# A change to a kernel

A Trainium2 kernel in raw Bass. Each change is traced through the code before it is run; then its result is given, and at the end why.

## The inputs

From the reference program:

~~~python
D_MODEL = 1024
BATCH = 1
SEQ = 512
DEPTH = 2
CTX_LEN = 256
GRID_W = 64
HEAD_DIM = 64
ROPE_BASE = 10000.0
EPS = 1e-6
NEG_INF = -1e30
GDN_HEADS = D_MODEL // 128
GDN_DIM = 64
GDN_CHUNK = 64
SHORT_CONV = 3
DIFF_HEADS = D_MODEL // 256
DIFF_DIM = 64
DIFF_VDIM = 2 * DIFF_DIM
Q_BLOCK = 128
SWA_HEADS = D_MODEL // 128
SWA_KV_HEADS = 2
SWA_GROUP = SWA_HEADS // SWA_KV_HEADS
SWA_WINDOW = 128
SWA_BLOCK = 128
HY_CH = D_MODEL // 2
HY_ORDER = 2
HY_BANDS = 16
HY_EMB = 1 + 2 * HY_BANDS
HY_HID = 64
HY_MIN_DECAY = math.log(1e-2) / 1.5
HY_MAX_DECAY = math.log(1e-2) / 0.3
D_FF = ((8 * D_MODEL // 3 + 127) // 128) * 128
FFN_CONV = 3
N_MOD = 6
AB_SPLITS = (3 * GDN_HEADS * GDN_DIM, GDN_HEADS * GDN_DIM, 2 * GDN_HEADS, 2 * GDN_HEADS,
             DIFF_HEADS * 2 * DIFF_DIM, DIFF_HEADS * 2 * DIFF_DIM, DIFF_HEADS * DIFF_VDIM)
AB_OUT = GDN_HEADS * GDN_DIM + DIFF_HEADS * DIFF_VDIM
CD_OUT = SWA_HEADS * HEAD_DIM + HY_CH
~~~

The reference program's inputs, by name, type and shape:

~~~text
x: float32 [1, 512, 1024]
c: float32 [1, 1024]
ctx: float32 [1, 256, 1024]
c_ctx: float32 [1024]
w_mod: float32 [2, 1024, 6144]
b_mod: float32 [2, 6144]
norm_g: float32 [2, 4, 1024]
ffn_w_up: float32 [2, 1024, 5632]
ffn_conv: float32 [2, 3, 5632]
ffn_w_down: float32 [2, 2816, 1024]
ab_w_in: float32 [1, 1024, 3616]
ab_w_out: float32 [1, 1024, 1024]
gdn_conv: float32 [1, 3, 1536]
gdn_a_log: float32 [1, 2, 8]
gdn_dt_bias: float32 [1, 2, 8]
gdn_norm_g: float32 [1, 64]
diff_lambda: float32 [1, 4, 64]
diff_norm_g: float32 [1, 128]
cd_w_in: float32 [1, 1024, 2304]
cd_w_out: float32 [1, 1024, 1024]
swa_sink: float32 [1, 8]
hy_conv: float32 [1, 3, 1536]
hy_w1: float32 [1, 33, 64]
hy_b1: float32 [1, 64]
hy_w2: float32 [1, 64, 64]
hy_b2: float32 [1, 64]
hy_w3: float32 [1, 64, 2048]
hy_freq: float32 [1, 2, 64]
hy_bias: float32 [1, 2, 512]
~~~

## The kernel

This version passes the check below. Parts that the changes do not touch are left out, as marked.

~~~python
import math
from contextlib import ExitStack
import numpy as np
import concourse.bass as bass
from concourse import mybir
F32 = mybir.dt.float32
ALU = mybir.AluOpType
ACT = mybir.ActivationFunctionType
AX = mybir.AxisListType
D = 1024
KT = D // 128
N_X, N_Z = 512, 256
N_ALL = N_X + N_Z
TX, TZ = N_X // 128, N_Z // 128
TT = TX + TZ
D_FF = 2816
FT = D_FF // 128
EPS = 1e-6
HEAD = 64
CHUNK = 64
GH = 8
PAIRS = GH // 2
GW = 512
# ... lines 24 to 28 left out
RING = 4
# ... lines 30 to 39 left out
def constant_tables():
    f = np.float32
    t = np.zeros((128, TABLE_COLS), f)
    def put(name, a, rows=128):
# ... lines 44 to 46 left out
    rot = np.zeros((128, 128))
# ... lines 48 to 91 left out
    fa = (f(2.0 * math.pi) * pos / f(n))[:, None] * np.linspace(1e-4, 15, 16, dtype=f)[None, :]
    feats = np.concatenate([tt[:, None], np.cos(fa), -np.sin(fa)], axis=-1)
    by_parity = np.concatenate([np.arange(0, n, 2), np.arange(1, n, 2)])
    put("feats", feats[by_parity].T, 33)
    lo, hi = math.log(1e-2) / 1.5, math.log(1e-2) / 0.3
    decay = np.exp(-tt[:, None] * np.abs(np.linspace(lo, hi, 512, dtype=f))[None, :]).astype(f)
    w = 2 * np.pi * (np.arange(N_FREQ // 2) + 0.5) / (2 * N_FREQ)
    ph = by_parity[:, None] * w[None, :]
    fwd = np.stack([np.cos(ph), np.sin(ph)]).astype(f)
    back = (np.stack([np.cos(ph.T), np.sin(ph.T)]) / N_FREQ).astype(f)
    return {"t_table": t, "t_decay": decay[by_parity], "t_fwd": fwd, "t_back": back}
class Core:
    def __init__(self, nc, a, ctx):
        self.nc, self.a, self.ctx = nc, a, ctx
        self.at = 0
        self.mem = ctx.enter_context(nc.sbuf_tensor("mem", [128, 53200], F32))
        self.ps = ctx.enter_context(nc.psum_tensor("banks", [128, 8, 512], F32))
        self.table, self.tab = self.room(TABLE_COLS), {}
        for name, (o, n) in _TABLE.items():
# ... lines 111 to 116 stand in the diff
        self.coef = self.room(64).rearrange("p (m v u k) -> p m v u k", m=2, v=2, u=2)
        self.stat = self.room(256)
        self.gates = self.room(4 * D).rearrange("p (v u d) -> p v u d", v=2, u=2)
        self.ht = self.room(KT * N_ALL)
        self.ring = self.room(RING * SLOT)
        self.small = self.room(12 * 96 + 16)
        self.arena = self.mem[:, self.at:53200]
        self.arena_size = 53200 - self.at
        self.loads, self.range_of, self.issued, self.used = [], {}, 0, {}
        self.slot_in = [ctx.enter_context(nc.semaphore(f"weights_in_{i}")) for i in range(RING)]
# ... lines 127 to 129 left out
    def room(self, n):
        self.at += n
        return self.mem[:, self.at - n:self.at]
    def plan(self, name, views):
        self.range_of[name] = (len(self.loads), len(self.loads) + len(views))
        self.loads += views
    def slot(self, n, k, cols):
        o = (n % RING) * SLOT
        return self.ring[:, o:o + k * cols].rearrange("p (k n) -> p k n", k=k)
    def issue(self, sp, stage, freed, ahead=RING, earlier=None):
        lo, hi = self.range_of[stage]
        for n in range(self.issued, min(hi + ahead, len(self.loads))):
            if n - RING >= lo:
                sp.wait_ge(*freed(n - RING - lo))
            elif earlier:
                sp.wait_ge(*earlier(n - lo))
            src = self.loads[n]
            sp.dma_start(self.slot(n, src.shape[1], src.shape[2]), src).then_inc(self.slot_in[n % RING], 16)
            self.issued = n + 1
    def stream(self, sp, stage, ahead=RING):
        hi = self.range_of[stage][1]
        for n in range(self.issued, min(hi + ahead, self.range_of["cd_out"][0] if hi < self.range_of["cd_out"][1] else len(self.loads))):
            if n - RING in self.used:
                sp.wait_ge(*self.used[n - RING])
            src = self.loads[n]
            sp.dma_start(self.slot(n, src.shape[1], src.shape[2]), src).then_inc(self.slot_in[n % RING], 16)
            self.issued = n + 1
    def prefetch(self, sp, stage):
        lo = self.range_of[stage][0]
        for n in range(lo, lo + RING):
            src = self.loads[n]
            sp.dma_start(self.slot(n, src.shape[1], src.shape[2]), src).then_inc(self.slot_in[n % RING], 16)
            self.issued = n + 1
    def arrived(self, pe, n):
        pe.wait_ge(self.slot_in[n % RING], 16 * (n // RING + 1))
def chain(eng, sem):
    count = [0]
    def link(ins):
        count[0] += 1
        ins.then_inc(sem, 1)
        eng.wait_ge(sem, count[0])
    return link
def stage(c):
    c.stage_n += 1
    c.used = {}
    n = c.stage_n
    if len(c.spent) > 100:
        c.nc.clear_and_free_semaphores(c.spent)
        c.nc.all_engine_barrier()
        c.spent = []
    def sem(name):
        c.spent.append(c.nc.alloc_semaphore(f"{name}_{n}"))
        return c.spent[-1]
    return ExitStack(), sem
# ... lines 184 to 188 left out
def gdn_tap(c, t, tile):
    return c.cols[:, 0, 80 + 12 * t + tile:81 + 12 * t + tile]
# ... lines 191 to 197 left out
class Modulation:
# ... lines 199 to 202 left out
        self.mod, self.bias = c.arena[:, o:o + 1536], c.arena[:, o + 1536:o + 3072]
# ... lines 204 to 223 left out
    def product(self, n, w, bank):
# ... lines 225 to 231 left out
    def drain(self, i, bank):
        c = self.c
        for g in range(4):
            p = slice(32 * g, 32 * g + 2)
            last = c.nc.vector.tensor_tensor(self.mod[p, 256 * i:256 * i + 256], c.ps[p, bank, 0:256],
                                             self.bias[p, 256 * i:256 * i + 256], ALU.add)
        return last
def ht_view(c):
    return c.ht.rearrange("p (k t) -> p k t", k=KT)
def token_tile(c, t):
    return c.x[:, t, :] if t < TX else c.z[:, t - TX, :]
def plan_all(c):
    a = c.a
    ktiles = lambda w: w.rearrange("(k p) n -> p k n", p=128)
    chunks = lambda w, n=256: [ktiles(w)[:, :, i:i + n] for i in range(0, w.shape[1], n)]
    down = lambda w: [ktiles(w)[:, h * 11:(h + 1) * 11, i:i + 128] for i in range(0, D, 128) for h in range(2)]
    def up(w):
        both = chunks(w)
        return [both[i] for j in range(11) for i in (j, 11 + j)]
    mods = lambda w: [ktiles(w)[:, k:k + 2, i * D:(i + 1) * D] for i in range(6) for k in range(0, KT, 2)]
    ab, cd = a["ab_w_in"][0], a["cd_w_in"][0]
# ... lines 253 to 260 stand in the diff
    c.plan("swa_q", chunks(cd[:, 0:512]))
    c.plan("hy_in", chunks(cd[:, 768:2304]))
    c.plan("swa_k", chunks(cd[:, 512:640], 128))
    c.plan("swa_v", chunks(cd[:, 640:768], 128))
# ... lines 265 to 357 stand in the diff
    for out, src, n in parts:
        step = v.scalar_tensor_tensor(out[:, 1:n], src[:, 0:n - 1], tap(0), out[:, 1:n], ALU.mult, ALU.add)
        if n == parts[-1][2]:
            link(step)
    for out, src, n in parts:
        step = v.scalar_tensor_tensor(out[:, 0:n - 1], src[:, 1:n], tap(2), out[:, 0:n - 1], ALU.mult, ALU.add)
    return step
def outc(c):
    return c.arena[:, 0:KT * N_ALL].rearrange("p (k t) -> p k t", k=KT)
def diff_buffers(c):
    o = KT * N_ALL
    qk = c.arena[:, o:o + 8 * N_ALL].rearrange("p (k t) -> p k t", k=8)
    v = c.arena[:, o + 8 * N_ALL:o + 8 * N_ALL + TT * 512].rearrange("p (t e) -> p t e", t=TT)
    return qk, v, o + 8 * N_ALL + TT * 512
def diff_attention(c):
    nc = c.nc
    st, sem = stage(c)
# ... lines 375 to 379 left out
    raw = out[:, 0:4, :]
# ... lines 381 to 389 left out
    scale = HEAD ** -0.5
# ... lines 391 to 398 left out
    with st, nc.Block() as block:
        scored, maxed, exped, weighed = [sem("scored_0"), sem("scored_1")], sem("maxed"), sem("exped"), sem("weighed")
        turned_ps, turned_sb, valued, kept = sem("turned_ps"), sem("turned_sb"), sem("valued"), sem("kept")
        rooted, normed, back, written = sem("rooted"), sem("normed"), sem("back"), sem("written")
        dve_chain, bank_shared, turned_x = sem("dve_chain"), sem("bank_shared"), sem("turned_x")
        squared, summed = sem("squared"), sem("summed")
# ... lines 405 to 407 left out
        def _(pe):
# ... lines 409 to 428 left out
            def turn_unit(u):
# ... lines 430 to 436 left out
                if u:
                    pe.wait_ge(kept, u)
# ... lines 439 to 456 left out
            for h in range(4):
                pe.wait_ge(normed, h + 1)
# ... lines 459 to 465 left out
        def _(act):
            def exps(u, s):
# ... lines 468 to 471 left out
                nc.scalar.activation(prob[:, u % 3, s, first:N_ALL], score(u, s)[:, first:N_ALL], ACT.Exp,
                                     bias=neg[:, u % 2, s:s + 1], scale=scale,
# ... lines 474 to 480 left out
            def keep(u):
                act.wait_ge(valued, u + 1)
                nc.scalar.activation(by_unit[:, place(u), :], valued_at, ACT.Copy,
                                     scale=inverse[:, u % 4, 0:1]).then_inc(kept, 1)
# ... lines 485 to 492 left out
            act.wait_ge(summed, 2)
            nc.scalar.activation(rstd, rstd, ACT.Sqrt, bias=EPS, scale=1.0 / 128).then_inc(rooted, 1)
            for h in range(4):
                act.wait_ge(back, h + 1)
                nc.scalar.activation(out[:, 4 + h, :], flat[:, (h % 2) * 1024:(h % 2) * 1024 + N_ALL], ACT.Copy,
                                     scale=c.stat[:, 204:205]).then_inc(written, 1)
        @block.gpsimd
        def _(pool):
            for u in range(n_units):
                pool.wait_ge(kept, u + 1)
                nc.gpsimd.tensor_tensor(squares[:, place(u), :], by_unit[:, place(u), :], by_unit[:, place(u), :],
                                        ALU.mult).then_inc(squared, 1)
        @block.vector
        def _(dve):
            link = chain(dve, dve_chain)
            of_head = lambda ap: ap.rearrange("p (h q) -> p h q", h=4)
            def sum_squares(tiles, done):
                dve.wait_ge(squared, done)
                nc.vector.tensor_reduce(of_head(rstd)[:, :, tiles], squares.rearrange("p (h q) e -> p h q e", h=4)[:, :, tiles],
                                        AX.X, ALU.add).then_inc(summed, 1)
# ... lines 513 to 520 left out
            def weigh(u):
# ... lines 522 to 524 left out
                if u >= 4:
                    dve.wait_ge(kept, u - 3)
# ... lines 527 to 541 left out
            dve.wait_ge(rooted, 1)
            link(nc.vector.reciprocal(rstd, rstd))
            for h in range(4):
                units_of = by_unit[:, h * TT:(h + 1) * TT, :]
                nc.vector.tensor_tensor(units_of, units_of, rstd[:, h * TT:(h + 1) * TT].unsqueeze(2)
                                        .to_broadcast([128, TT, 128]), ALU.mult).then_inc(normed, 1)
def gdn_buffers(c):
    o = KT * N_ALL
    qkv = c.arena[:, o:o + 12 * N_ALL].rearrange("p (k t) -> p k t", k=12)
    gate = c.arena[:, o + 12 * N_ALL:o + 16 * N_ALL].rearrange("p (k t) -> p k t", k=4)
    return qkv, gate, o + 16 * N_ALL
# ... lines 553 to 560 left out
def head_norm(c, buf, tiles, n_sum, extra, finish, sq, root):
    nc = c.nc
    st, sem = stage(c)
    sq, root = (ap.rearrange("p (b t) -> p b t", t=N_ALL) for ap in (sq, root))
    flat = c.ps.rearrange("p b n -> p (b n)")
    with st, nc.Block() as block:
        squared, summed, logged, rooted, dve_chain = \
            (sem(n) for n in ("squared", "summed", "logged", "rooted", "dve_chain"))
        @block.tensor
        def _(pe):
            for n in range(len(tiles)):
                pe.wait_ge(squared, n + 1)
                if n >= 4:
                    pe.wait_ge(logged, n - 3)
                s = (n % 4) * 2
                nc.tensor.matmul(c.ps[:, s, :], c.tab["heads"], sq[:, n % 2, 0:N_X], start=True, stop=True)
                nc.tensor.matmul(c.ps[:, s + 1, 0:N_Z], c.tab["heads"], sq[:, n % 2, N_X:N_ALL],
                                 start=True, stop=True).then_inc(summed, 1)
        @block.scalar
        def _(act):
            def square(n):
                if n < len(tiles):
                    if n >= 2:
                        act.wait_ge(summed, n - 1)
                    nc.scalar.activation(sq[:, n % 2, :], buf[:, tiles[n], :], ACT.Square).then_inc(squared, 1)
            square(0)
            for n in range(len(tiles)):
                square(n + 1)
                act.wait_ge(summed, n + 1)
                nc.scalar.activation(root[:, n, :], flat[:, (n % 4) * 1024:(n % 4) * 1024 + N_ALL],
                                     ACT.Ln, bias=EPS, scale=1.0 / n_sum).then_inc(logged, 1)
            for n in range(len(tiles)):
                act.wait_ge(logged, n + 1)
                nc.scalar.activation(root[:, n, :], root[:, n, :], ACT.Exp, bias=extra(n),
                                     scale=-0.5).then_inc(rooted, 1)
        @block.vector
        def _(dve):
            link = chain(dve, dve_chain)
# ... lines 599 to 604 stand in the diff
    o = gdn_buffers(c)[2]
    return view(c.ring[:, 0:n]), view(c.ht[:, 0:n]), [view(c.ht[:, n:2 * n]), view(c.arena[:, o:o + n])]
def idle_tables(c):
    o = _TABLE["win_l"][0]
    return [c.table[:, o + 512 * i:o + 512 * i + 512] for i in range((TABLE_COLS - o) // 512)]
def reload_tables(c, sp, loaded):
    for o, n in ((_TABLE["cos"][0], 1024), (_TABLE["win_l"][0], TABLE_COLS - _TABLE["win_l"][0])):
        sp.dma_start(c.table[:, o:o + n], c.a["t_table"][:, o:o + n]).then_inc(loaded, 16)
def chunk_products(c):
    nc = c.nc
    st, sem = stage(c)
    qkv, _, _ = gdn_buffers(c)
    q, k, v = (qkv[:, 4 * i:4 * i + 4, :] for i in range(3))
# ... lines 618 to 620 left out
    q_and_k = qkv.rearrange("p (u k) t -> p k u t", u=3)[:, :, 0:2]
# ... lines 622 to 650 left out
        def _(act):
            for g in range(groups):
                act.wait_ge(turned, g + 1)
                copy = lambda dst, src: nc.scalar.activation(dst, src, ACT.Copy)
                place(copy, g, 0, False)
                place(copy, g, 1, False).then_inc(act_drained, 1)
        @block.vector
        def _(dve):
            for g in range(groups):
                dve.wait_ge(act_drained, g + 1)
                place(nc.vector.tensor_copy, g, 0, True)
                place(nc.vector.tensor_copy, g, 1, True)
                dve.wait_ge(multiplied, g + 1)
                for half in range(2):
                    t = slice(128 * g + 64 * half, 128 * g + 64 * half + 64)
                    both = bank(g, 2 + half).rearrange("p (u v e) -> p u v e", u=2, v=4)
                    for r in range(2):
                        nc.vector.tensor_tensor(k_q[r][:, :, t], both[:, 0], c.tab["tri"][:, 64 * r:64 * r + 64]
                                                .unsqueeze(1).to_broadcast([128, 4, 64]), ALU.mult)
                    last = nc.vector.tensor_copy(k_k[:, :, t], both[:, 1])
                last.then_inc(dve_drained, 1)
class DeltaBuffers:
    def __init__(self, c):
        qkv, _, o = gdn_buffers(c)
# ... lines 675 to 680 left out
        self.kd, self.Y, self.S, self.T, self.X, self.D = (take(2) for _ in range(6))
        self.A, self.E, self.qd = (take(4) for _ in range(3))
        self.g_tri, self.kept, self.r, self.k_tail = take(4)
        self.v_new = self.r
def delta_rule(c):
    nc = c.nc
    st, sem = stage(c)
# ... lines 688 to 690 left out
    half = lambda ap, r: ap[:, 256 * r:256 * r + 256]
# ... lines 692 to 694 left out
    rows = lambda name, s: small(c, name)[:, 8 * s:8 * s + 8].unsqueeze(2).to_broadcast([128, 8, 64])
# ... lines 696 to 709 left out
    with st, nc.Block() as block:
# ... lines 711 to 717 left out
        state, v_ready, kept = (sem(n) for n in ("state", "v_ready", "kept"))
# ... lines 719 to 963 left out
        def _(dve):
# ... lines 965 to 980 left out
            def turn_inverse_of_four(s):
                dve.wait_ge(of_four[s % 2], s // 2 + 1)
                v.transpose(m.X[s % 2], m.D[s % 2]).then_inc(level_sb[s % 2], 1)
# ... lines 984 to 987 left out
            def grow(s, n):
                dve.wait_ge(level_ps[s % 2], PE_STEPS * (s // 2) + 4 + 2 * n)
                v.tensor_tensor(m.D[s % 2], m.D[s % 2], c.ps[:, LEVEL[s % 2], :], ALU.subtract).then_inc(level_sb[s % 2], 1)
            def turn(s, n):
                dve.wait_ge(level_sb[s % 2], DVE_STEPS * (s // 2) + 5 + 3 * n)
                v.transpose(m.X[s % 2], m.D[s % 2]).then_inc(level_sb[s % 2], 1)
# ... lines 994 to 998 left out
            def states(s):
                for r in range(2):
                    dve.wait_ge(state_ps[r], s + 1)
                dve.wait_ge(kept, s + 1)
# ... lines 1003 to 1020 left out
            for b in range(-2, STEPS // 2):
# ... lines 1022 to 1057 left out
                if ahead:
                    grow_and_turn(ahead, 2)
                if later:
                    distances(later[1])
                if ahead:
                    for s in ahead:
                        mask_level(s, 3)
                if later:
                    decay_a(later[1])
# ... lines 1067 to 1077 stand in the diff
    gain = c.stat[:, 205:206]
    st, sem = stage(c)
    gain_in = sem("gain_in")
    with st:
        with nc.Block() as block:
            @block.sync
            def _(sp):
                for hh in range(2):
                    sp.dma_start(gain[64 * hh:64 * hh + 64, :], a["gdn_norm_g"][0].unsqueeze(1)).then_inc(gain_in, 16)
                c.prefetch(sp, "ab_out")
                reload_tables(c, sp, c.tables_back)
                sp.dma_start(c.x, a["x"][0].rearrange("(t p) d -> p t d", p=128)).then_inc(gain_in, 16)
                sp.dma_start(c.z, a["ctx"][0].rearrange("(t p) d -> p t d", p=128)).then_inc(gain_in, 16)
                sp.wait_ge(gain_in, 64)
    def finish(link, y, root, n):
        link(nc.vector.scalar_tensor_tensor(y, y, gain, root, ALU.mult, ALU.mult))
        return nc.vector.tensor_tensor(y, y, gate[:, n, :], ALU.mult)
    head_norm(c, outc(c), range(4), HEAD, lambda n: 0.0, finish, c.ht[:, 0:2 * N_ALL], c.ht[:, 2 * N_ALL:6 * N_ALL])
# ... lines 1096 to 1101 left out
def mix_and_up(c, l, z, name, src):
    nc, a = c.nc, c.a
    st, sem = stage(c)
# ... lines 1105 to 1110 left out
    ht = ht_view(c)
# ... lines 1112 to 1120 left out
    with st, nc.Block() as block:
        product, act_out, dve_out, squared = (sem(n) for n in ("product", "act_out", "dve_out", "squared"))
        summed, rooted, scaled_branch, added = (sem(n) for n in ("summed", "rooted", "scaled_branch", "added"))
        norm_rooted, scaled, turned, act_norm, dve_norm = (sem(n) for n in ("norm_rooted", "scaled", "turned",
                                                                          "act_norm", "dve_norm"))
        act_chain, up_product, drained, convolved, gated, done, dve_chain = \
            (sem(n) for n in ("act_chain", "up_product", "drained", "convolved", "gated", "done", "dve_chain"))
        @block.sync
        def _(sp):
            first_up = lambda i: (product, len(units) - per_pair + 2 * (i + 1))
            c.issue(sp, f"up{l}", lambda j: (up_product, 2 * (2 * (j // 2) + 2)), earlier=first_up)
        @block.tensor
        def _(pe):
            def unit(n):
# ... lines 1135 to 1142 left out
                last.then_inc(product, 1)
# ... lines 1144 to 1182 left out
            for n in range(begun, FT):
                for half in range(2):
                    if n % 2 == 0:
                        c.arrived(pe, up_lo + 2 * (n // 2) + half)
                    if n >= 2:
                        pe.wait_ge(convolved, 2 * (n - 2) + half + 1)
# ... lines 1189 to 1200 left out
        def _(act):
# ... lines 1202 to 1240 left out
            def gate(n):
                act.wait_ge(convolved, 2 * n + 2)
                f(gbuf[:, n % 2, 0:n_all], gbuf[:, n % 2, 0:n_all], ACT.Silu).then_inc(gated, 1)
            for n in range(FT):
                for half in range(2):
# ... lines 1246 to 1249 left out
                    dst = gbuf[:, n % 2, :] if half else hidden[:, n, :]
                    f(dst[:, 0:N_X], c.ps[:, bank, :], ACT.Identity, scale=middle_tap(n, half)).then_inc(drained, 1)
                    if z:
                        f(dst[:, N_X:n_all], c.ps[:, bank + 1, 0:z], ACT.Identity,
                          scale=middle_tap(n, half)).then_inc(drained, 1)
# ... lines 1255 to 1258 left out
        def _(dve):
            v = nc.vector
            link = chain(dve, dve_chain)
            per = 2 if z else 1
# ... lines 1263 to 1278 left out
            def scale(i):
# ... lines 1280 to 1309 left out
            for n in range(FT):
                for half in range(2):
                    dve.wait_ge(drained, per * (2 * n + half + 1))
                    bank = 4 * (n % 2) + 2 * half
                    dst = gbuf[:, n % 2, :] if half else hidden[:, n, :]
# ... lines 1315 to 1324 left out
        self.turned, self.columns, self.gate_rows, self.gate, self.gates_dve, self.gates_act = (
            sem(n) for n in ("columns_turned", "columns", "gate_rows", "gate", "gates_dve", "gates_act"))
# ... lines 1327 to 1381 left out
class RowChain:
    def __init__(self, c, sem, n_chunks, ht=None, y=None):
        self.c, self.ht = c, ht
# ... lines 1385 to 1395 left out
    def branch_root(self, act, i):
        act.wait_ge(self.summed, i + 1)
        self.c.nc.scalar.activation(self.rstd[:, i:i + 1], self.rstd[:, i:i + 1], ACT.Sqrt, bias=EPS,
                                    scale=1.0 / D).then_inc(self.rooted, 1)
# ... lines 1400 to 1409 left out
    def norm_root(self, act, i, ready=None):
# ... lines 1411 to 1415 left out
        c.nc.scalar.activation(self.norm_rstd[:, i:i + 1], norm_squares(c)[:, i:i + 1], ACT.Sqrt, bias=EPS,
                               scale=1.0 / D).then_inc(self.norm_rooted, 1)
# ... lines 1418 to 1424 left out
    def turn(self, pe, i, banks, depth=1):
# ... lines 1426 to 1453 left out
    def __init__(self, c, l, groups, sem, rows, side=None):
        self.c, self.rows, self.side = c, rows, side
        self.lo = c.range_of[f"down{l}"][0]
        self.units = [(u, j, t) for u, group in enumerate(groups) for j in range(self.CHUNKS) for t in group]
        self.n_banks = 6 if side is None else self.BANKS
        self.product, self.act_out, self.dve_out = sem("down_product"), sem("down_act_out"), sem("down_dve_out")
# ... lines 1460 to 1492 left out
        _, j, t = self.units[n]
# ... lines 1494 to 1497 left out
        _, j, t = self.units[n]
# ... lines 1499 to 1508 left out
        _, j, t = self.units[n]
# ... lines 1510 to 1515 left out
    def __init__(self, c, name, n_tiles, dst, kind, sem, banks, z=0, taps=None, cols=256, work=None, turn_banks=(6, 7)):
        self.c, self.name, self.n_tiles, self.dst, self.kind, self.z, self.taps = c, name, n_tiles, dst, kind, z, taps
        self.turn_banks = turn_banks
        self.lo, self.per, self.banks, self.cols = c.range_of[name][0], cols // 128, banks, cols
        self.per_tile = 2 if z else 1
        names = ("product", "drained", "done", "rotated", "chain")
        self.product, self.drained, self.done, self.rotated, self.dve_chain = (sem(f"{name}_{n}") for n in names)
# ... lines 1523 to 1529 left out
    def rotate(self, pe, n):
        c = self.c
        pe.wait_ge(self.drained, self.per_tile * n + 1)
        behind = len(set(self.turn_banks))
        if n >= behind:
            pe.wait_ge(self.done, n - behind + 1)
        c.nc.tensor.matmul(c.ps[:, self.turn_banks[n % 2], :], c.tab["rot"], self.raw[:, n % 2, :],
                           start=True, stop=True).then_inc(self.rotated, 1)
    def tensor(self, pe, ht, between=None):
        c, slots = self.c, len(self.banks)
# ... lines 1540 to 1579 left out
        link = chain(dve, self.dve_chain)
# ... lines 1581 to 1583 left out
                v.tensor_tensor(self.turned_cos[:, n % 2, :], self.raw[:, n % 2, :], c.tab["cos"], ALU.mult)
                dve.wait_ge(self.rotated, n + 1)
                link(v.tensor_tensor(self.turned_sin[:, n % 2, :], c.ps[:, self.turn_banks[n % 2], :], c.tab["sin"], ALU.mult))
# ... lines 1587 to 1595 left out
    st, sem = stage(c)
    ht = c.arena[:, 0:KT * N_ALL].rearrange("p (k t) -> p k t", k=KT)
    _, q, k_, _, v_, _, _, u, work = cd_buffers(c)
    rows = RowChain(c, sem, Down.CHUNKS, ht)
# ... lines 1600 to 1611 left out
        c.used[v_lo] = (v_product, TT)
        @block.sync
        def _(sp):
            for name in ("down0", "swa_q", "hy_in", "swa_k", "swa_v"):
                c.stream(sp, name, 0 if name == "swa_v" else RING)
        @block.gpsimd
        def _(pool):
            net.load(pool)
            down.load_side(pool)
# ... lines 1621 to 1764 left out
    st, sem = stage(c)
    rows = RowChain(c, sem, Down.CHUNKS)
    down = Down(c, 1, [(0, 1), (2, 3)], sem, rows)
    n_units, half = len(down.units), len(down.units) // 2
    with st, nc.Block() as block:
        @block.sync
        def _(sp):
            c.stream(sp, "down1")
            for t in range(TX):
                sp.wait_ge(rows.added, t + 1)
                sp.dma_start(c.a["out"][0, t * 128:(t + 1) * 128, :], c.x[:, t, :]).then_inc(c.stored, 16)
            sp.wait_ge(c.stored, 16 * TX)
        @block.tensor
        def _(pe):
            for n in range(n_units):
                down.unit(pe, n)
        @block.scalar
        def _(act):
            for n in range(n_units):
                if n % 2 == 0:
                    down.keep_act(act, n)
                if n:
                    down.square(act, n - 1)
                if n == half + 1:
                    for i in range(2):
                        rows.branch_root(act, i)
            down.square(act, n_units - 1)
            for i in range(2, TX):
                rows.branch_root(act, i)
        @block.vector
        def _(dve):
            for n in range(n_units):
                if n == half:
                    for i in range(2):
                        rows.sum_squares(dve, i, half)
                if n == half + 2:
                    for i in range(2):
                        rows.add(dve, i)
                if n % 2:
                    down.keep_dve(dve, n)
            for i in range(2, TX):
                rows.sum_squares(dve, i, n_units)
            for i in range(2, TX):
                rows.add(dve, i)
# ... lines 1809 to 1811 left out
        self.raw = at[:, 0:192].rearrange("p (s v) -> p s v", v=8)
# ... lines 1813 to 1816 left out
        self.came, self.product, self.kept, self.picked, self.sums, self.act_step, self.dve_step, self.rates_in = (
            sem(n) for n in names)
# ... lines 1819 to 1879 left out
        self.dve(eng, v.tensor_scalar(self.small("work"), alpha, -1.0, None, ALU.mult))
        self.dve(eng, v.tensor_tensor(self.small("work"), self.small("work"), alpha, ALU.min))
# ... lines 1882 to 1905 left out
        c.nc.tensor.matmul(c.ps[:, bank, 288:384], c.tab["heads"], small(c, "g"), start=True, stop=True)\
# ... lines 1907 to 1928 left out
        self.rows = c.small[:, 768:1024].rearrange("p (u d) -> p u d", u=4)
# ... lines 1930 to 1952 left out
def first_block(c):
    nc, a = c.nc, c.a
    st, sem = stage(c)
    ht = ht_view(c)
    out = outc(c).rearrange("p k t -> p (k t)")
    qk, v_, _ = diff_buffers(c)
    batch_rows = qk.rearrange("p k t -> p (k t)")[:, 0:512].rearrange("p (j c) -> p j c", j=4)
    taps = [a["ffn_conv"][l].rearrange("t (u c) -> t u c", c=128) for l in range(2)]
# ... lines 1961 to 1969 left out
    rows = RowChain(c, sem, 1, ht, y)
# ... lines 1971 to 1979 left out
    with st, nc.Block() as block:
# ... lines 1981 to 1996 left out
        def _(sp):
            sp.dma_start(c.table[:, 0:128], a["t_table"][:, 0:128]).then_inc(ident_in, 16)
            for j, views in enumerate(batches):
                r = 0
                for v in views:
                    sp.dma_start(batch_rows[r:r + v.shape[0], j, :], v).then_inc(rows_in, 16)
                    r += v.shape[0]
            c.stream(sp, "mod0", ahead=1)
            sp.dma_start(c.table[:, 128:TABLE_COLS], a["t_table"][:, 128:TABLE_COLS]).then_inc(table_in, 16)
            c.stream(sp, "diff_qk")
            c.stream(sp, "diff_v")
        @block.gpsimd
        def _(pool):
            gates.load(pool)
            m.load_gains(pool, gain_in)
            lam.load(pool)
            weights = a["w_mod"][0].rearrange("(k p) n -> p k n", p=128)
            for q in range(n_first, m.LOADS):
                if q >= n_first + 2:
                    pool.wait_ge(mod_product, q - 1)
                k, i = 2 * (q % 4), q // 4
                pool.dma_start(side_weights[q % 2], weights[:, k:k + 2, i * D:(i + 1) * D]).then_inc(side_in[q % 2], 16)
        @block.tensor
        def _(pe):
# ... lines 2021 to 2054 left out
            for n, (j, t) in enumerate(v_units):
                bank = n % 4
                if n < 4:
                    pe.wait_ge(diff_qk.drained, 16)
# ... lines 2059 to 2069 left out
                if n == 5:
                    pe.wait_ge(mod_drained, 6)
                    pe.wait_ge(diff_qk.done, 8)
# ... lines 2073 to 2078 left out
        def _(act):
# ... lines 2080 to 2084 left out
            nc.scalar.activation(c.sc.rearrange("p k u -> p u k"),
                                 c.cols[:, 0, 64:80].rearrange("p (u k) -> p u k", u=2), ACT.Silu).then_inc(cond, 1)
# ... lines 2087 to 2100 left out
            for n, (j, t) in enumerate(v_units):
                if n % 2 == 0:
                    act.wait_ge(v_product, n + 1)
                    nc.scalar.activation(v_[:, t, 256 * j:256 * j + 256], c.ps[:, n % 4, 0:256], ACT.Copy).then_inc(v_act, 1)
# ... lines 2105 to 2107 left out
        def _(dve):
            v = nc.vector
            for j, n in enumerate(sizes):
                dve.wait_ge(rows_turned, j + 1)
                v.tensor_copy(c.cols[:, j, 0:n], c.ps[:, j, 0:n]).then_inc(columns, 1)
# ... lines 2113 to 2147 left out
                if n == 3:
                    drain(dve, 5)
                    dve.wait_ge(mod_drained, 6)
                    dve.wait_ge(gain_in, m.GAINS_IN)
                    spread.weight_gates(dve)
                if n == 6:
                    spread.keep_columns(dve, 1, (4, 5, 6, 7))
                if n >= 8:
                    spread.keep_gate_dve(dve, n - 8, (n - 8) // 2, n % 2, (4, 5, 6, 7))
# ... lines 2157 to 2166 stand in the diff
    mix_and_up(c, 0, N_Z, "ab_out", outc(c))
    down_and_project(c)
def cd_buffers(c):
    at = [KT * N_ALL]
    def take(n):
        at[0] += n
        return c.arena[:, at[0] - n:at[0]]
    out = c.arena[:, 0:KT * N_X].rearrange("p (k t) -> p k t", k=KT)
# ... lines 2175 to 2178 left out
    work = c.arena[:, at[0]:at[0] + 3072]
# ... lines 2180 to 2182 left out
    return out, q, k, k2, v, prob, turned, u, work
# ... lines 2184 to 2202 left out
        self.cols = c.stat[0:HEAD, 240:244]
# ... lines 2204 to 2209 left out
class FilterFeatures:
# ... lines 2211 to 2213 left out
    def __init__(self, c, hy, sem, bank):
        self.c, self.hy, self.bank = c, hy, bank
        self.came, self.product, self.chained, self.sined = (sem(n) for n in ("net_in", "net_product", "net_chained", "sined"))
    def load(self, eng):
# ... lines 2218 to 2220 left out
        for i, v in enumerate((a["hy_b1"][0], a["hy_b2"][0], a["hy_freq"][0, 0], a["hy_freq"][0, 1])):
            eng.dma_start(hy.cols[:, i:i + 1], v.unsqueeze(1)).then_inc(self.came, 16)
    def multiply(self, pe, i):
# ... lines 2224 to 2231 left out
        last.then_inc(self.product, 1)
    def reduce(self, dve, i):
        c, hy = self.c, self.hy
        v, h, n = c.nc.vector, (hy.h1, hy.h2)[i], hy.part
        done = [6 * i]
        def link(ins):
            done[0] += 1
            ins.then_inc(self.chained, 1)
            dve.wait_ge(self.chained, done[0])
        dve.wait_ge(self.came, 96)
        dve.wait_ge(self.product, i + 1)
# ... lines 2243 to 2252 left out
class Filters:
    STEPS = 16
    def __init__(self, c, hy, sem, banks):
        self.c, self.hy, self.banks = c, hy, banks
# ... lines 2257 to 2296 left out
    def keep(self, act, n):
        c = self.c
        lags_before, lag = self.lag_step(n)
        for part in range(2):
# ... lines 2301 to 2303 left out
            scale = c.tab["nonzero"] if lag and part and n % 8 == 0 else 1.0
# ... lines 2305 to 2322 left out
    def weigh(self, pool, n):
# ... lines 2324 to 2328 left out
        if lag:
            raw = [hy.lag_raw[2 * (n % 2) + part] for part in range(2)]
# ... lines 2331 to 2368 left out
        f(hy.root0, hy.root0, ACT.Exp, scale=-0.5).then_inc(self.norm_done, 1)
        f(hy.root1, hy.root1, ACT.Exp, scale=-0.5).then_inc(self.norm_done, 1)
def attention_and_filters(c):
    nc, a = c.nc, c.a
    st, sem = stage(c)
    out, q_, k_, k2, v_, prob, turned, _, _ = cd_buffers(c)
# ... lines 2375 to 2379 left out
    scale = HEAD ** -0.5
# ... lines 2381 to 2383 left out
    cols = lambda p: 128 * len(tiles(pairs[p][0]))
# ... lines 2385 to 2387 left out
    with st, nc.Block() as block:
        names = ("sink_in", "ready", "bank_shared", "maxed", "exped", "sink_exped", "weighed", "turned_ps", "turned_sb",
                 "valued", "written", "dve_chain")
        sink_in, ready, bank_shared, maxed, exped, sink_exped, weighed, turned_ps, turned_sb, valued, written, dve_chain = \
# ... lines 2392 to 2395 left out
        def _(sp):
            sp.dma_start(sink, a["swa_sink"][0].partition_broadcast(128)).then_inc(sink_in, 16)
            filters.load(sp)
# ... lines 2399 to 2456 left out
        def _(act):
            def exps(u):
# ... lines 2459 to 2464 left out
                nc.scalar.activation(prob[:, u % 4, 0:n], score(p, hh), ACT.Exp, bias=neg[:, u % 4:u % 4 + 1],
                                     scale=scale, accum_out=total[:, u % 4:u % 4 + 1]).then_inc(exped, 1)
                h = 2 * pairs[p][1] + hh
                nc.scalar.activation(sink_exp[:, u % 4:u % 4 + 1], sink[:, h:h + 1], ACT.Exp,
                                     bias=neg[:, u % 4:u % 4 + 1]).then_inc(sink_exped, 1)
# ... lines 2470 to 2489 left out
        def _(pool):
            for n in range(Filters.STEPS):
                filters.weigh(pool, n)
# ... lines 2493 to 2537 left out
    st, sem = stage(c)
# ... lines 2539 to 2553 left out
        def _(sp):
            for s in range(2):
                sp.dma_start(hy.back[:, s], a["t_back"][s].rearrange("(t p) n -> p t n", p=128)).then_inc(back_in, 16)
            sp.wait_ge(spec_done, 4)
            c.prefetch(sp, "cd_out")
# ... lines 2559 to 2614 left out
        def _(act):
            copy = lambda dst, src: nc.scalar.activation(dst, src, ACT.Copy)
            for n in range(0, 8, 2):
                act.wait_ge(turned, n + 1)
                copy((hy.v, hy.x1)[n // 4][:, n % 4, :], c.ps[:, n, :]).then_inc(v_act, 1)
            for order in range(2):
                for f in range(2):
                    g = 2 * order + f
                    if g:
                        act.wait_ge(spec_c, g)
                        act.wait_ge(spec_s, g)
                    for s in range(2):
                        act.wait_ge(product, 4 * g + s + 1)
                        copy(z(s, 0), c.ps[:, bank(order, f) + 2 * s, :]).then_inc(even_out, 1)
            for k in range(4):
                act.wait_ge(z_turned, k + 1)
                nc.scalar.activation(hy.z1b[:, k, :], c.ps[:, bank(1, 1) + k, :], ACT.Copy, scale=hy_bias_col(c, k)).then_inc(z_kept, 1)
# ... lines 2632 to 2725 left out
~~~

## The check

Each version is built for the chip and then run in the instruction-level simulator with its race detector on. The run must end, and the outputs must be finite and agree with the reference within bounds. A version can fail by a data race, a semaphore race, a deadlock, NaN or inf, wrong values, a read of memory that it has not written, or a refusal by the build. The simulator fills memory that was never written with NaN and refuses most reads of bytes that still belong to an earlier tile.

## Change 1, to the kernel above

~~~diff
--- before.py
+++ after.py
@@ -111,6 +111,7 @@
             self.tab[name] = self.table[:, o:o + n]
         self.x = self.room(TX * D).rearrange("p (t d) -> p t d", d=D)
         self.z = self.room(TZ * D).rearrange("p (t d) -> p t d", d=D)
+        self.rows = self.mem[:, self.at - TT * D:self.at]
         self.cols = self.room(512).rearrange("p (j c) -> p j c", j=4)
         self.sc = self.room(16).rearrange("p (k u) -> p k u", u=2)
         self.modc = self.room(64).rearrange("p (v k u) -> p v k u", v=4, u=2)
@@ -253,8 +254,8 @@
     c.plan("mod0", mods(a["w_mod"][0])[0:8])
     c.plan("diff_qk", chunks(ab[:, 2080:3104]))
     c.plan("diff_v", chunks(ab[:, 3104:3616]))
+    c.plan("gdn_qkv", chunks(ab[:, 0:1536]))
     c.plan("gdn_gate", chunks(ab[:, 1536:2048]))
-    c.plan("gdn_qkv", chunks(ab[:, 0:1536]))
     c.plan("ab_out", chunks(a["ab_w_out"][0]))
     c.plan("up0", up(a["ffn_w_up"][0]))
     c.plan("down0", down(a["ffn_w_down"][0]) * 2)
@@ -265,93 +266,6 @@
     c.plan("cd_out", chunks(a["cd_w_out"][0]))
     c.plan("up1", up(a["ffn_w_up"][1]))
     c.plan("down1", down(a["ffn_w_down"][1]) * 2)
-def project_features(c, name, n_tiles, dst, kind, z=N_Z, taps=None, cols=256, ahead=RING):
-    nc = c.nc
-    st, sem = stage(c)
-    lo, _ = c.range_of[name]
-    ht = ht_view(c)
-    per = cols // 128
-    slots = 3
-    work = c.arena[:, c.arena_size - 3072:].rearrange("p (n b t) -> p n b t", n=3, b=2)
-    raw, turned_cos, turned_sin = work[:, 0], work[:, 1], work[:, 2]
-    conv = kind.startswith("conv")
-    per_tile = 2 if z else 1
-    with st, nc.Block() as block:
-        product, drained, done, last_out = sem("product"), sem("drained"), sem("done"), sem("last_out")
-        rotated, dve_chain = sem("rotated"), sem("dve_chain")
-        @block.sync
-        def _(sp):
-            c.issue(sp, name, lambda j: (product, per * (j + 1)), ahead)
-        @block.tensor
-        def _(pe):
-            def rotate(n):
-                pe.wait_ge(drained, per_tile * n + 1)
-                if n >= 2:
-                    pe.wait_ge(done, n - 1)
-                nc.tensor.matmul(c.ps[:, 6 + n % 2, :], c.tab["rot"], raw[:, n % 2, :],
-                                 start=True, stop=True).then_inc(rotated, 1)
-            for n in range(n_tiles):
-                if n >= slots:
-                    pe.wait_ge(drained, per_tile * (n - slots + 1))
-                    if conv:
-                        pe.wait_ge(done, n - slots + 1)
-                if n % per == 0:
-                    c.arrived(pe, lo + n // per)
-                w = c.slot(lo + n // per, KT, cols)[:, :, n % per * 128:n % per * 128 + 128]
-                for k in range(KT):
-                    last = nc.tensor.matmul(c.ps[:, 2 * (n % slots), :], w[:, k, :], ht[:, k, 0:N_X],
-                                            start=k == 0, stop=k == KT - 1)
-                    if z:
-                        last = nc.tensor.matmul(c.ps[:, 2 * (n % slots) + 1, 0:z], w[:, k, :],
-                                                ht[:, k, N_X:N_X + z], start=k == 0, stop=k == KT - 1)
-                last.then_inc(product, 1)
-                if kind == "rope" and n:
-                    rotate(n - 1)
-            if kind == "rope":
-                rotate(n_tiles - 1)
-        @block.scalar
-        def _(act):
-            def finish(n):
-                act.wait_ge(done, n + 1)
-                nc.scalar.activation(dst[:, n, :], dst[:, n, :], ACT.Silu).then_inc(last_out, 1)
-            for n in range(n_tiles):
-                act.wait_ge(product, n + 1)
-                px, pz = c.ps[:, 2 * (n % slots), :], c.ps[:, 2 * (n % slots) + 1, 0:z]
-                if kind == "rope":
-                    if n >= 2:
-                        act.wait_ge(done, n - 1)
-                    nc.scalar.activation(raw[:, n % 2, :], px, ACT.Copy).then_inc(drained, 1)
-                elif conv:
-                    nc.scalar.activation(dst[:, n, 0:N_X], px, ACT.Identity, scale=taps(1, n)).then_inc(drained, 1)
-                else:
-                    nc.scalar.activation(dst[:, n, 0:N_X], px, ACT.Silu if kind == "silu" else ACT.Copy)\
-                        .then_inc(drained, 1)
-                if z:
-                    if conv:
-                        nc.scalar.activation(dst[:, n, N_X:N_X + z], pz, ACT.Identity,
-                                             scale=taps(1, n)).then_inc(drained, 1)
-                    else:
-                        nc.scalar.activation(dst[:, n, N_X:N_X + z], pz, ACT.Silu if kind == "silu" else ACT.Copy)\
-                            .then_inc(drained, 1)
-                if kind == "conv_silu" and n:
-                    finish(n - 1)
-            if kind == "conv_silu":
-                finish(n_tiles - 1)
-        @block.vector
-        def _(dve):
-            link = chain(dve, dve_chain)
-            for n in range(n_tiles):
-                if kind == "rope":
-                    dve.wait_ge(drained, per_tile * n + 1)
-                    nc.vector.tensor_tensor(turned_cos[:, n % 2, :], raw[:, n % 2, :], c.tab["cos"], ALU.mult)
-                    dve.wait_ge(rotated, n + 1)
-                    link(nc.vector.tensor_tensor(turned_sin[:, n % 2, :], c.ps[:, 6 + n % 2, :], c.tab["sin"], ALU.mult))
-                    nc.vector.tensor_tensor(dst[:, n, 0:N_X], turned_cos[:, n % 2, :], turned_sin[:, n % 2, :],
-                                            ALU.add).then_inc(done, 1)
-                elif conv:
-                    dve.wait_ge(drained, per_tile * (n + 1))
-                    convolve(c, link, dst[:, n, :], c.ps[:, 2 * (n % slots), :], c.ps[:, 2 * (n % slots) + 1, :], z,
-                             lambda t: taps(t, n)).then_inc(done, 1)
 def convolve(c, link, y, px, pz, z, tap):
     v = c.nc.vector
     parts = [(y[:, 0:N_X], px, N_X)] + ([(y[:, N_X:N_X + z], pz, z)] if z else [])
@@ -599,6 +513,98 @@
             for n in range(len(tiles)):
                 dve.wait_ge(rooted, n + 1)
                 finish(link, buf[:, tiles[n], :], root[:, n, :], n)
+def gdn_projections(c):
+    nc = c.nc
+    st, sem = stage(c)
+    ht = ht_view(c)
+    qkv, gate, o = gdn_buffers(c)
+    sq = c.arena[:, o:o + 2 * N_ALL].rearrange("p (b t) -> p b t", b=2)
+    root = c.rows.rearrange("p (n t) -> p n t", n=8)
+    n_tiles, n_conv, n_norm, behind = 16, 12, 8, 3
+    lo = c.range_of["gdn_qkv"][0]
+    assert c.range_of["gdn_gate"][0] == lo + n_conv // 2
+    banks = lambda n: (2 * (n % 3), 2 * (n % 3) + 1)
+    sums = c.ps[:, 6:8, :].rearrange("p b n -> p (b n)")
+    with st, nc.Block() as block:
+        names = ("product", "drained", "convolved", "finished", "squared", "summed", "kept", "logged", "rooted", "normed",
+                 "dve_chain")
+        product, drained, convolved, finished, squared, summed, kept, logged, rooted, normed, dve_chain = (sem(n) for n in names)
+        for n in range(0, n_tiles, 2):
+            c.used[lo + n // 2] = (product, n + 2)
+        @block.sync
+        def _(sp):
+            c.stream(sp, "gdn_qkv", 2)
+            c.stream(sp, "gdn_gate", 0)
+        @block.tensor
+        def _(pe):
+            for n in range(n_tiles):
+                if n >= 3:
+                    pe.wait_ge(drained, 2 * (n - 2))
+                    if n - 3 < n_conv:
+                        pe.wait_ge(convolved, n - 2)
+                if n % 2 == 0:
+                    c.arrived(pe, lo + n // 2)
+                w = c.slot(lo + n // 2, KT, 256)[:, :, n % 2 * 128:n % 2 * 128 + 128]
+                x, z = banks(n)
+                for k in range(KT):
+                    nc.tensor.matmul(c.ps[:, x, :], w[:, k, :], ht[:, k, 0:N_X], start=k == 0, stop=k == KT - 1)
+                    last = nc.tensor.matmul(c.ps[:, z, 0:N_Z], w[:, k, :], ht[:, k, N_X:N_ALL], start=k == 0, stop=k == KT - 1)
+                last.then_inc(product, 1)
+                m = n - behind
+                if 0 <= m < n_norm:
+                    pe.wait_ge(squared, m + 1)
+                    if m:
+                        pe.wait_ge(kept, m)
+                    nc.tensor.matmul(c.ps[:, 6, :], c.tab["heads"], sq[:, m % 2, 0:N_X], start=True, stop=True)
+                    nc.tensor.matmul(c.ps[:, 7, 0:N_Z], c.tab["heads"], sq[:, m % 2, N_X:N_ALL],
+                                     start=True, stop=True).then_inc(summed, 1)
+        @block.scalar
+        def _(act):
+            f = nc.scalar.activation
+            def finish(n):
+                act.wait_ge(convolved, n + 1)
+                f(qkv[:, n, :], qkv[:, n, :], ACT.Silu).then_inc(finished, 1)
+                if n < n_norm:
+                    act.wait_ge(finished, n + 1)
+                    if n >= 2:
+                        act.wait_ge(summed, n - 1)
+                    f(sq[:, n % 2, :], qkv[:, n, :], ACT.Square).then_inc(squared, 1)
+            for n in range(n_conv):
+                act.wait_ge(product, n + 1)
+                x, z = banks(n)
+                f(qkv[:, n, 0:N_X], c.ps[:, x, :], ACT.Identity, scale=gdn_tap(c, 1, n)).then_inc(drained, 1)
+                f(qkv[:, n, N_X:N_ALL], c.ps[:, z, 0:N_Z], ACT.Identity, scale=gdn_tap(c, 1, n)).then_inc(drained, 1)
+                if n:
+                    finish(n - 1)
+            finish(n_conv - 1)
+            for i in range(2):
+                act.wait_ge(kept, 4 * i + 4)
+                half = root[:, 4 * i:4 * i + 4, :]
+                f(half, half, ACT.Ln, bias=EPS).then_inc(logged, 1)
+            for i in range(2):
+                act.wait_ge(logged, i + 1)
+                half = root[:, 4 * i:4 * i + 4, :]
+                f(half, half, ACT.Exp, bias=0.0 if i else math.log(GW // GH) * -0.5, scale=-0.5).then_inc(rooted, 1)
+            for n in range(n_conv, n_tiles):
+                act.wait_ge(product, n + 1)
+                x, z = banks(n)
+                f(gate[:, n - n_conv, 0:N_X], c.ps[:, x, :], ACT.Silu).then_inc(drained, 1)
+                f(gate[:, n - n_conv, N_X:N_ALL], c.ps[:, z, 0:N_Z], ACT.Silu).then_inc(drained, 1)
+        @block.vector
+        def _(dve):
+            link = chain(dve, dve_chain)
+            for n in range(n_conv):
+                x, z = banks(n)
+                dve.wait_ge(drained, 2 * (n + 1))
+                convolve(c, link, qkv[:, n, :], c.ps[:, x, :], c.ps[:, z, :], N_Z, lambda t: gdn_tap(c, t, n)).then_inc(convolved, 1)
+                m = n - behind
+                if 0 <= m < n_norm:
+                    dve.wait_ge(summed, m + 1)
+                    nc.vector.tensor_copy(root[:, m, :], sums[:, 0:N_ALL]).then_inc(kept, 1)
+            for i in range(2):
+                dve.wait_ge(rooted, i + 1)
+                half = qkv[:, 4 * i:4 * i + 4, :]
+                nc.vector.tensor_tensor(half, half, root[:, 4 * i:4 * i + 4, :], ALU.mult).then_inc(normed, 1)
 def chunk_tables(c):
     view = lambda ap: ap.rearrange("p (k t) -> p k t", k=4)
     n = 4 * N_ALL
@@ -1067,11 +1073,6 @@
                 if ahead:
                     for s in ahead:
                         grow(s, 3)
-def norm_qk(c):
-    buf, _, o = gdn_buffers(c)
-    head_norm(c, buf, range(8), 1, lambda n: math.log(GW // GH) * -0.5 if n < 4 else 0.0,
-              lambda link, y, root, n: c.nc.vector.tensor_tensor(y, y, root, ALU.mult),
-              c.arena[:, o:o + 2 * N_ALL], c.ht)
 def gdn_output(c):
     nc, a = c.nc, c.a
     _, gate, o = gdn_buffers(c)
@@ -2157,10 +2158,7 @@
 def layer_ab(c):
     first_block(c)
     diff_attention(c)
-    project_features(c, "gdn_gate", 4, gdn_buffers(c)[1], "silu")
-    project_features(c, "gdn_qkv", 12, gdn_buffers(c)[0], "conv_silu", taps=lambda t, n: gdn_tap(c, t, n),
-                     ahead=0)
-    norm_qk(c)
+    gdn_projections(c)
     chunk_products(c)
     delta_rule(c)
     gdn_output(c)
~~~

### Trace

1. Hunks in order.
 - `Core.__init__`: `self.rows` is a view of `mem` over the last `TT * D` = 6144 columns before `at`.
 - `plan_all`: `gdn_qkv` (6 loads) now precedes `gdn_gate` (2 loads).
 - `project_features` is removed, with its two blocks and their semaphores.
 - `gdn_projections` is added: banks 0 to 7, 11 semaphores, buffers `qkv`, `gate`, `sq`, `root`, weights through `c.stream`.
 - `norm_qk` is removed.
 - `layer_ab` calls `gdn_projections` once in place of three stages.

2. The `rows` view. `x` takes TX*D = 4096 columns and `z` takes 2048, with nothing between. So `mem[:, self.at - TT * D:self.at]` is exactly `x` plus `z`, no more. `root` is `rows` as 8 by 768 = 6144, a full fit. No memory is added.

3. Does overwriting `x` and `z` destroy the residual? The next user of it is `mix_and_up`, after `gdn_output`. There `sp.dma_start(c.x, a["x"][0]...)` and the same for `c.z` refill both, and `sp.wait_ge(gain_in, 64)` covers 2 gains + 2 loads at 16 each. For layer 0 the residual is the raw input, so the refill is right. Whether unseen lines of `diff_attention` keep something there for a later stage cannot be read. The whole refill shows that the region counts as disposable by then.

4. Load numbering. `mod0` is 0 to 7, `diff_qk` 8 to 11, `diff_v` 12 and 13, `gdn_qkv` 14 to 19, `gdn_gate` 20 and 21, `ab_out` from 22. `c.stream(sp, "diff_v")` in `first_block` has hi = 14, so by its end the loads up to 17 are issued, the last four of them qkv chunks, where it used to be two gate and two qkv chunks. Counts and slots are as before; only sources changed. `assert c.range_of["gdn_gate"][0] == lo + n_conv // 2` gives 20 == 14 + 6.

5. The ring in the new block. `c.used[14]` = (product, 2), up to `c.used[21]` = (product, 16). `c.stream(sp, "gdn_qkv", 2)` runs n = 18 to 21: it waits for product 2, 4, 6, 8, the last readers of loads 14 to 17. Load 18 overwrites slot 2 after tiles 0 and 1. The second stream call has range(22, 22), empty, so nothing lands in the ring while `chunk_tables` uses it later. `stage` sets `c.used = {}` before these entries are made, so they stay. PE needs load 18 at tile 8: product 2 was long since given. For load 14 `arrived` wants 16 * (14 // 4 + 1) = 64 on slot 2, after loads 2, 6, 10, 14: correct. Load 20 needs 96 on slot 0, after loads 0, 4, 8, 12, 16, 20: correct, and each load is issued once its predecessor's arrival has been seen by PE.

6. Product banks. Tile n writes banks 2*(n%3) and the next. At n = 3 PE waits for drained 2 and convolved 1: both ACT copies and the DVE convolution of tile 0. At n = 8: drained 12, convolved 6, tile 5. At n = 14: drained 24, convolved 12, tile 11. At n = 15, n-3 = 12 is a gate tile that DVE never reads, and drained 26 covers its two copies. DVE reads a bank only after `drained` 2*(n+1), so ACT and DVE do not overlap on one tile's banks. The Trainium skill's PSUM page calls any two engines in one bank and quadrant a collision; the waits separate each pair.

7. Bank 6 and 7. PE writes sum m after kept m, meaning DVE has copied sum m-1. DVE copies after summed m+1. `sums[:, 0:N_ALL]` covers bank 6 whole and 256 columns of bank 7, both written with `start=True`. The copy spans banks in one instruction, fp32 into SBUF; the skill states that trn2 may read several banks with one instruction.

8. `sq`. ACT writes `sq[:, n % 2]` for n >= 2 after summed n-1, so tile n-2 has been read. PE reads after squared m+1. The Square reads `qkv` after `act.wait_ge(finished, n + 1)`, so the Silu has landed. Its arena address is the one `norm_qk` used.

9. Can PE, ACT and DVE wait in a ring? PE trip 3: product 3, then squared 1 and the sum of m = 0. Squared 1 is from `finish(0)` in ACT trip 1, which needs product 2 and convolved 1. DVE trip 3 convolves tile 3, then waits for summed 1 from PE trip 3, which needs nothing of DVE beyond convolved 1. General trip j: PE needs kept j-3, set in DVE trip j-1, which needs summed j-3 from PE trip j-1. It also needs squared j-2, from `finish(j-3)` in ACT trip j-2, needing summed j-4 from PE trip j-2. Each arrow goes back, or from PE j to DVE j.

10. The tail. Norm tiles run n = 3 to 10, so kept ends at 8. ACT after `finish(11)` waits for kept 4 and 8, then Ln, then Exp after logged 1 and 2. Could PE be stuck meanwhile? PE trips 12 to 14 need only conv tiles; trip 15 needs gate tile 12, product 13, after the roots. The roots need only DVE trip 10. No cycle.

11. Does DVE's last multiply race with ACT on `qkv`? Silu of tiles 0 to 7 was observed by ACT's own `finished` waits before the Exp that raises `rooted`. The Square reads reach DVE through squared, PE and summed 8. `root` copies reach ACT by `kept`, and Exp results by `rooted`. So each pair is closed.

12. Values. Ln with bias EPS and scale 1 equals the former `1.0 / n_sum` with n_sum = 1. Half 0 (q, tiles 0 to 3) gets log(64) * -0.5, half 1 gets 0.0, as `norm_qk` had for n < 4. The gate uses Silu from PSUM as before. `root` had been in `c.ht`, which the later gate tiles still need; the new place avoids that.

13. `convolve` raises `convolved` on the z part's last step; the x part's final step comes earlier on VectorE, whose queue is strict FIFO by the skill. The chain counts only its own links, and `tensor_copy` between two convolutions touches neither their operands nor `dve_chain`.

14. Removed waits: `issue` and its `freed` went with the blocks; `c.used` takes their part. `project_features` and `norm_qk` have no other printed caller. The stages drop from 6 + 6 + 5 = 17 semaphores to 11, which may move the point where `len(c.spent) > 100` clears; entries of `used` do not outlive a stage, so no printed wait depends on that point.

15. Weighing. No fault was reached. The riskiest new access is `root` over `x` and `z`, closed by the two reloads in `gdn_output` with `sp.wait_ge(gain_in, 64)`. Next is the interleaving of sums and products, closed by `kept` and the three-trip lag. The remaining doubt is in unseen lines. A pass is forecast.

Verdict before the run: it passes the check (chance of passing: 88 in 100).

### Result

The version passed the check. It also gave the right result on a Trainium2 chip.

## Why change 1 passed

A near version failed with a data race:

~~~text
RaceCondition: Single-core race (core 0)
WRITE(mem) without proper synchronization with prior op WRITE(mem) that updates weights_in_3 to 96, but this WRITE only waited on weights_in_3 >= 80. The prior op is SDMA packets on HWDGE queue of SP (qSPDynamicHW) engines 0,1,2,3,4,5,6,7,8,9,10,11,12,13,14,15 (#37 on engine 0).
Prior Instruction I-2481 :  SP DMACopy wait:S[product_3]>=12 out=[dt.float32@mem_set+27121:[[53200, 128], [256, 8], [1, 256]]] in=[dt.float32@in_ab_w_out_set+256:[[1024, 128], [131072, 8], [1, 256]]] queue=qSPDynamicHW mode=Copy oob_is_err=True cce_op=AluOpType.bypass single_packet=False ant_dge_precooked=True  update:S[weights_in_3]+=16
[cut]
~~~

From that version to this one:

~~~diff
--- before.py
+++ after.py
@@ -534,5 +534,5 @@
         @block.sync
         def _(sp):
-            c.stream(sp, "gdn_qkv")
+            c.stream(sp, "gdn_qkv", 2)
             c.stream(sp, "gdn_gate", 0)
         @block.tensor
~~~

The easiest place to break is where the stage's weight stream stops. `c.stream(sp, "gdn_qkv", 2)` has `hi` = 20, so it issues loads 18 to 21, the last `gdn_qkv` and `gdn_gate` chunks. `c.stream(sp, "gdn_gate", 0)` then has an empty range. PE waits for all four through `c.arrived`, and `ab_out` (from load 22) is left to `c.prefetch(sp, "ab_out")` in `gdn_output`.

The near version used the default `RING` = 4, so the range reached 24 and loads 22 and 23 went out too. The prior instruction fits load 23: its source is `in_ab_w_out_set+256`, its wait is `product_3` >= 12 (`c.used[19]`), and its increment takes `weights_in_3` to 16 * (23 // 4 + 1) = 96.

No wait in `gdn_projections` asks for that arrival. The last one on slot 3 is load 19, at 80, which is the message's figure. The second write is cut from the message, so what made it is not shown. `prefetch` starts again at `lo` whatever `issued` says and would put load 23 into slot 3 again without a wait, though it would first put load 22 into slot 2; a write to the ring by a left-out line of an earlier stage is also possible. The rule, from the message, is that a write over a DMA's destination must be ordered after that DMA's completion, which a wait for `weights_in_3` >= 96 would have shown here.

The reuse of `x` and `z` as `root` is closed by the reload and `sp.wait_ge(gain_in, 64)`.

The trace in hindsight. The forecast was right. Step 5 decided it: loads 18 to 21, an empty second range, and nothing more into the ring. It tied this to `chunk_tables` alone and did not mention that `prefetch` would issue the same loads again.

Step 9 is false in "PE trip 3: product 3": tile 3 raises `product` to 4 before the sum. Its last sentence also leaves out the same-trip arrows from PE j to ACT j (`product`, `summed`) and from ACT j to DVE j (`drained`); they close no ring. Step 10 is false in "The roots need only DVE trip 10": on ACT `finish(11)` comes first and waits for `convolved` 12, from DVE trip 11. That trip needs `drained` 24, so no cycle follows.

The pass in the simulator and on the chip settles the doubt in step 3 about unseen users of `x` and `z`. Step 13 needs no unseen line: the start of `convolve` stands in the diff and the rest is printed.

To carry over. When a weight stream's look-ahead changes, work out the last load it issues and check that each load's arrival is waited for before anything later writes the same slot; `prefetch` here ignores `issued` and waits for nothing.
